# A change to a kernel

A Trainium2 kernel in Tile. Each change is traced through the code before it is run; then its result is given, and at the end why.

## The inputs

From the reference program:

~~~python
D_MODEL = 2048
BATCH = 1
SEQ = 512
DEPTH = 1
MIX_WIDTH = D_MODEL
ATTN_HEADS = 8
HEAD_DIM = 128
ATTN_WIDTH = ATTN_HEADS * HEAD_DIM
LRU_HEADS = 8
LRU_WIDTH = MIX_WIDTH - ATTN_WIDTH
LRU_BLOCK = LRU_WIDTH // LRU_HEADS
CONV_WIDTH = 4
LRU_C = 8.0
D_FF = 4 * D_MODEL
Q_BLOCK = 128
N_MOD = 6
IN_COLS = 3 * ATTN_WIDTH + 2 * LRU_WIDTH
EPS = 1e-6
kernel_name = "hymba_stickbreak_rglru_sqrelu_adaln"
_drawn_inputs = setup_inputs
def setup_inputs(seed: int = 0) -> dict:
    key = jax.random.key(seed)
    ks = jax.random.split(key, 24)
    f32 = jnp.float32
    nrm = lambda k, shape, s: jax.random.normal(k, shape, f32) * s
    u = jax.random.uniform(ks[11], (DEPTH, LRU_WIDTH), f32, 0.9, 0.999)
    a_base = u ** (1.0 / LRU_C)
    lru_lambda = jnp.log(a_base) - jnp.log1p(-a_base)
    return {
        "x": nrm(ks[0], (BATCH, SEQ, D_MODEL), 1.0),
        "c": nrm(ks[1], (BATCH, D_MODEL), 1.0),
        "w_ada": nrm(ks[2], (DEPTH, D_MODEL, N_MOD * D_MODEL), 0.5 * D_MODEL ** -0.5),
        "b_ada": nrm(ks[3], (DEPTH, N_MOD * D_MODEL), 0.02),
        "g_norm_mix": 1.0 + nrm(ks[4], (DEPTH, D_MODEL), 0.02),
        "w_in": nrm(ks[5], (DEPTH, D_MODEL, IN_COLS), D_MODEL ** -0.5),
        "w_conv": nrm(ks[6], (DEPTH, CONV_WIDTH, LRU_WIDTH), CONV_WIDTH ** -0.5),
        "b_conv": nrm(ks[7], (DEPTH, LRU_WIDTH), 0.02),
        "w_rg_a": nrm(ks[8], (DEPTH, LRU_HEADS, LRU_BLOCK, LRU_BLOCK), LRU_BLOCK ** -0.5),
        "b_rg_a": nrm(ks[9], (DEPTH, LRU_WIDTH), 0.02),
        "w_rg_x": nrm(ks[10], (DEPTH, LRU_HEADS, LRU_BLOCK, LRU_BLOCK), LRU_BLOCK ** -0.5),
        "b_rg_x": nrm(ks[12], (DEPTH, LRU_WIDTH), 0.02),
        "lru_lambda": lru_lambda,
        "g_attn_out": 1.0 + nrm(ks[13], (DEPTH, ATTN_WIDTH), 0.02),
        "g_lru_out": 1.0 + nrm(ks[14], (DEPTH, LRU_WIDTH), 0.02),
        "w_out": nrm(ks[15], (DEPTH, MIX_WIDTH, D_MODEL), MIX_WIDTH ** -0.5),
        "g_norm_mlp": 1.0 + nrm(ks[16], (DEPTH, D_MODEL), 0.02),
        "w_mlp_in": nrm(ks[17], (DEPTH, D_MODEL, D_FF), D_MODEL ** -0.5),
        "w_mlp_out": nrm(ks[18], (DEPTH, D_FF, D_MODEL), D_FF ** -0.5),
        "g_norm_final": 1.0 + nrm(ks[19], (D_MODEL,), 0.02),
    }
def setup_inputs(seed=0):
    import zlib
    import numpy as np
    out = dict(_drawn_inputs(seed))
    spreads = {}
    factors = {'g_norm_mix': 8.0,
     'b_conv': 4.353,
     'b_rg_a': 37.388,
     'b_rg_x': 30.725,
     'g_attn_out': 105.027,
     'g_lru_out': 111.875,
     'g_norm_mlp': 17.925,
     'g_norm_final': 24.5}
    for name, (base, spread) in spreads.items():
        noise = np.random.default_rng([zlib.crc32(name.encode()), seed]).standard_normal(out[name].shape)
        drawn = base * np.exp(spread * noise) if base else spread * noise
        out[name] = __import__('jax').numpy.asarray(drawn.astype(out[name].dtype))
    for name, factor in factors.items():
        out[name] = (out[name] * factor).astype(out[name].dtype)
    return out
~~~

## The kernel

This version passes the check below. Parts that the changes do not touch are left out, as marked.

~~~python
import itertools
import math
from contextlib import ExitStack
import concourse.bass as bass
import concourse.tile as tile
from concourse import bass_isa
from concourse import mybir
from concourse._compat import with_exitstack
F32 = mybir.dt.float32
F32R = mybir.dt.float32r
AF = mybir.ActivationFunctionType
ALU = mybir.AluOpType
PSUM = bass.MemoryType.PSUM
P = 128
S = 512
D = 2048
NK = D // P
HEADS = 8
AW = 1024
DFF = 8192
EPS = 1e-6
QSCALE = 128.0 ** -0.5
C_BADA = 0
C_GMIX = 96
C_GMLP = 112
C_GFIN = 128
C_GATT = 144
C_GLRU = 152
C_CONV = 160
C_BCONV = 192
C_BRA = 200
C_BRX = 208
C_LAM = 216
NPK = 224
SH1, SC1, GT1, SH2, SC2, GT2 = range(6)
URGENT = 150
EVAC = 88
PAD, SHIFT = 8, 16
BUFS = {"cb": 2, "a": 64, "ga": 2, "n": 5}
COLS = {
    "wr": 512, "wh": 512, "wl": 512, "x": 1024, "cb": 1024, "tt": 1280, "n": 512, "a": 512, "ga": 4,
    "raw": 1024, "ts": 1024, "w3": 768, "w4": 1024, "w5": 1024, "shift": SHIFT,
}
STAGES = {
    "front": ("left", {"wr": 4, "wh": 3, "wl": 3}),
    "rows": ("right", {"x": 4, "tt": 4}),
    "sums": ("right", {"ts": 2, "raw": 3, "w4": 4}),
    "mlp": ("left", {"shift": 1, "w5": 1, "w3": 6}),
}
BANKS = ["mm"] * 4 + ["z"] * 3 + ["o"]
BANKS2 = ["o"] + ["z"] * 3 + ["mm"] * 4
PBUFS = {"mm": 4, "z": 3, "o": 1}
@with_exitstack
def hybrid_layer_kernel(
    ctx: ExitStack,
    tc: tile.TileContext,
    xT: bass.AP,
    c: bass.AP,
    w_adaT: bass.AP,
    pk: bass.AP,
    w_in: bass.AP,
    w_rg: bass.AP,
    w_out: bass.AP,
    w_mlp_in: bass.AP,
    w_mlp_out: bass.AP,
    outT: bass.AP,
):
    nc = tc.nc
    sp = ctx.enter_context(tc.tile_pool(name="sp", bufs=1))
    region = {}
    pools, split_tag = {}, itertools.cycle(["w4"] * 4 + ["w5"])
    def stage(name):
        side, tags = STAGES[name]
        for tag in [t for t, (_, _, s) in pools.items() if s == side]:
            del pools[tag]
        region[side].close()
        pool = region[side].enter_context(tc.tile_pool(name=name, bufs=1, reuse_waits="tile", side=side))
        for tag, bufs in tags.items():
            pools[tag] = pool, bufs, side
            new(tag)
    pp = ctx.enter_context(tc.tile_pool(name="pp", bufs=1, space=PSUM))
    dp = ctx.enter_context(tc.tile_pool(name="dp", bufs=1, space=bass.MemoryType.DRAM))
    count = [0]
    def T(tag, dt=F32, cols=None):
        return new(next(split_tag) if tag == "w4" else tag, dt, cols)
    def new(tag, dt=F32, cols=None):
        count[0] += 1
        pool, bufs = (sp, BUFS[tag]) if tag in BUFS else pools[tag][:2]
        return pool.tile([P, cols or COLS[tag]], dt, tag=tag, name=f"{tag}_{count[0]}", bufs=bufs)
    def bank(tag):
        count[0] += 1
        return pp.tile([P, S], F32, tag=tag, name=f"ps_{tag}_{count[0]}", bufs=PBUFS[tag])
    def const(cols, name, dt=F32):
        return sp.tile([P, cols], dt, tag=name, name=name)
    act = nc.scalar.activation
    stt = nc.vector.scalar_tensor_tensor
    tt = nc.vector.tensor_tensor
    mm = nc.tensor.matmul
    def f32(ap):
        return ap.bitcast(F32)
    def low(out, full, high):
        tt(out=out, in0=full, in1=f32(high), op=ALU.subtract)
    def split(full, tag):
        h = T(tag, F32R)
        act(h, full, AF.Copy)
        lo = T(tag, F32R)
        low(lo, full, h)
        return h, lo
    vec = const(NPK, "vec")
    ones, ntri, nones_r = const(P, "ones"), const(P, "ntri", F32R), const(P, "nones_r", F32R)
    top = ctx.enter_context(tc.tile_pool(name="top", bufs=1, side="right"))
    cmask, eps, gm2 = const(P, "cmask"), const(1, "eps"), const(NK, "gm2")
    nspl, spe, shb = const(HEADS, "nspl"), const(HEADS, "spe"), const(2 * HEADS, "shb")
    mods, gm1, spl = (top.tile([P, n], F32, tag=t, name=t) for n, t in ((96, "mods"), (NK, "gm1"), (HEADS, "spl")))
    region |= {side: ctx.enter_context(ExitStack()) for side in ("right", "left")}
    new("ga")
    const(PAD, "pad")
    cb = [T("cb"), T("cb")]
    for tag in ("n", "a"):
        new(tag)
    stage("rows")
    stage("front")
    nc.scalar.dma_start(vec, pk)
    def col(base, j):
        return vec[:, base + j : base + j + 1]
    def triangles():
        nones = T("n", cols=P)
        nc.gpsimd.memset(nones, -1.0)
        ntri_f = T("n", cols=P)
        nc.gpsimd.affine_select(
            out=ntri_f, in_=nones, pattern=[[-1, P]], compare_op=ALU.is_ge, fill=0.0, base=0, channel_multiplier=1
        )
        nc.gpsimd.memset(cmask, 0.0)
        nc.gpsimd.affine_select(
            out=cmask, in_=cmask, pattern=[[1, P]], compare_op=ALU.is_gt, fill=-1e30, base=0, channel_multiplier=-1
        )
        act(ntri, ntri_f, AF.Copy)
        act(nones_r, nones, AF.Copy)
    nc.vector.memset(ones, 1.0)
    nc.vector.memset(eps, EPS)
    crow = T("tt")
    nc.sync.dma_start(crow[0:1, :1024], c[:, 1024:])
    nc.sync.dma_start(cb[0], c[:, :1024].broadcast_to([P, 1024]))
    act(cb[0], cb[0], AF.Silu)
    for i in range(2):
        v = slice(i * S, (i + 1) * S)
        ps = bank("mm")
        mm(ps, ones[0:1, :], crow[0:1, v], start=True, stop=True)
        act(cb[1][:, v], ps, AF.Silu)
    def later(ins):
        return tc.keep_in_program_order(ins)
    def mod(m, j):
        return mods[:, m * NK + j : m * NK + j + 1]
    class Rows:
        def __init__(self, *ms):
            self.todo = [(m * NK + j, q) for m in ms for j in range(NK) for q in range(2)]
            self.tiles = {}
        def load(self, n, tags):
            queue = nc.sync if tags is MID else nc.sync if tags is LATE else nc.sync
            for _ in range(n):
                if self.todo and tags:
                    i, q = self.todo.pop(0)
                    t = T(next(tags))[:, :1024]
                    later(queue.dma_start(t, w_adaT[i * P : (i + 1) * P, q * 1024 : (q + 1) * 1024]))
                    self.tiles[i, q] = t
        def row(self, m, j, tags, q=None):
            i = m * NK + j
            if q in (None, 0):
                self.ga = T("ga")
            for q_ in (0, 1) if q is None else (q,):
                if (i, q_) not in self.tiles:
                    self.load(2, tags)
                t = self.tiles.pop((i, q_))
                ins = stt(
                    out=t, in0=t, scalar=1.0, in1=cb[q_], op0=ALU.mult, op1=ALU.mult, accum_out=self.ga[:, q_ : q_ + 1],
                )
                if q is not None:
                    later(ins)
                del t
                if tags is not MID:
                    self.load(1, tags)
            if q != 0:
                stt(
                    out=mod(m, j), in0=self.ga[:, 0:1], scalar=self.ga[:, 1:2], in1=col(C_BADA, i), op0=ALU.add, op1=ALU.add,
                )
    rows, rows2 = Rows(SC1, SH1), Rows(GT1, SC2, SH2)
    MID = itertools.cycle(["x"])
    LATE = itertools.cycle(["x", "tt"])
    tags2 = [MID]
    def weights(src, tag=None, urgent=URGENT, pin=False):
        n = src.shape[-1] if len(src.shape) == 2 else src.shape[1] * src.shape[2]
        with tc.high_priority(offset=urgent):
            r = T("wr" if tag not in ("w3", "w4", "ts") else "raw")
            dst = r[:, :n] if len(src.shape) == 2 else r[:, :n].rearrange("p (a b) -> p a b", b=src.shape[2])
            dma = nc.sync.dma_start(dst, src)
            if pin:
                later(dma)
            if tag in ("w4", "ts"):
                both = T(tag, F32R)
                h, lo = both[:, :S], both[:, S : 2 * S]
            else:
                h, lo = T(tag or "wh", F32R), T(tag or "wl", F32R)
            act(h[:, :n], r[:, :n], AF.Copy)
            low(lo[:, :n], r[:, :n], h[:, :n])
        return h, lo
    class Half:
        def __init__(self, ap, tok):
            self.ap, self.tok = ap, tok
        def __getitem__(self, at):
            assert at[1] == self.tok
            return self.ap
    def mm3(out, wh, wl, ah, al, start, stop, pin=False, **kw):
        first = mm(out, wh, ah, start=start, stop=False, **kw)
        if pin:
            later(first)
        mm(out, wh, al, start=False, stop=False, **kw)
        mm(out, wl, ah, start=False, stop=stop, **kw)
    def blk(o):
        return slice(o * P, (o + 1) * P)
    class Lane:
        def __init__(self):
            self.queue, self.wait = [], 0.0
        def add(self, *gens):
            self.queue += gens
        def next(self):
            if not self.queue:
                return False
            try:
                self.wait += next(self.queue[0]) or 0.0
            except StopIteration:
                self.queue.pop(0)
            return True
        def run(self, dt):
            self.wait -= dt
            while self.wait <= 1e-6 and self.next():
                pass
            if not self.queue:
                self.wait = max(self.wait, 0.0)
        def drain(self):
            while self.next():
                pass
            self.wait = 0.0
    bg, bgl, bg2 = Lane(), Lane(), Lane()
    def tick(dt=1.0):
        for lane in (bg, bgl, bg2):
            lane.run(dt)
    def ending(load, step, ks, done, dt=0.5):
        w = [load(k) for k in ks]
        for o in range(4):
            for k, w_ in zip(ks, w):
                step(k, w_, [o])
            done(o)
            tick(dt)
    def group(banks, ks, src, operand, done, begun=(0, None)):
        def step(k, w, os=range(4)):
            for o in os:
                mm3(banks[o], w[0][:, blk(o)], w[1][:, blk(o)], *operand(k), k == ks[0], k == ks[-1])
        for i, k in enumerate(ks[:-2]):
            if i == begun[0] and begun[1]:
                begun[1]()
            step(k, weights(src(k)))
            tick()
        ending(lambda k: weights(src(k)), step, ks[-2:], done)
    def rnorm(*args):
        return list(rnorm_steps(*args))[1]
    def rnorm_steps(accs, n, ptag, tok=slice(0, S), r=None):
        m = T("n")[:, tok]
# ... lines 268 to 276 left out
        r = r_[:, tok]
        ins = act(r, ps, AF.Ln, bias=eps[:, 0:1], scale=1.0 / n)
        if ptag is None:
            later(ins)
        ins = nc.vector.tensor_scalar(out=m, in0=ps, scalar1=1.0 / n, scalar2=EPS, op0=ALU.mult, op1=ALU.add)
        if ptag is None:
            later(ins)
        act(r, r, AF.Exp, scale=-0.5)
        tt(out=m, in0=m, in1=r, op=ALU.mult)
# ... lines 286 to 288 left out
    def add_square(acc, src, tmp, first):
        if first:
            act(acc, src, AF.Square)
        else:
            act(tmp, src, AF.Square)
            tt(out=acc, in0=acc, in1=tmp, op=ALU.add)
    XR, XG = 3 * AW, 4 * AW
    acc = T("n")
    xs, xhl, hT = {}, {}, {}
    def load_x(k):
        xs[k] = T("a")
        with tc.high_priority(offset=XPRI):
            ins = nc.sync.dma_start(xs[k], xT[blk(k), :])
            if k == 0:
                later(ins)
        add_square(acc, xs[k], T("n"), k == 0)
    def prep1(k, tags):
        rows.row(SC1, k, tags)
        g = gm1[:, k : k + 1]
        stt(out=g, in0=mod(SC1, k), scalar=1.0, in1=col(C_GMIX, k), op0=ALU.add, op1=ALU.mult)
        h, lo = T("a", F32R), T("a", F32R)
        act(h, xs[k], AF.Copy, scale=g)
        stt(out=lo, in0=xs[k], scalar=g, in1=f32(h), op0=ALU.mult, op1=ALU.subtract)
        xhl[k] = h, lo
    def prep2(k):
        rows.row(SH1, k, EARLY)
        t = xs[k]
        stt(out=t, in0=t, scalar=gm1[:, k : k + 1], in1=r1, op0=ALU.mult, op1=ALU.mult)
        h, lo = T("a", F32R), T("a", F32R)
        act(h, t, AF.Identity, bias=mod(SH1, k))
        stt(out=lo, in0=t, scalar=mod(SH1, k), in1=f32(h), op0=ALU.add, op1=ALU.subtract)
        hT[k] = (h, lo)
    def copy(i, out, src):
        if i % 2:
            act(out, src, AF.Copy)
        else:
            nc.vector.tensor_copy(out, src)
    AHEAD, XPRI = 3, 42
    def weights1(k, halves=(0, 1)):
        return [weights(w_in[blk(k), XR + i * 512 : XR + (i + 1) * 512], tag="a", urgent=min(k * 28, URGENT), pin=True) for i in halves]
    RPRI = 250
    EARLY = itertools.cycle(["x", "tt"] * 3 + ["x"])
# ... lines 331 to 338 left out
    for k in range(NK):
        if k + 1 < NK:
# ... lines 341 to 344 left out
            if k + 3 == NK - 1:
                with tc.high_priority(offset=RPRI):
                    r1_gen = rnorm_steps([acc], D, None)
                    next(r1_gen)
            if k + 1 == NK - 1:
                with tc.high_priority(offset=RPRI):
                    r1 = next(r1_gen)
            prep1(k + 1, EARLY)
# ... lines 353 to 363 left out
    for o in range(8):
        t = T("a")
        act(t, banks[o], AF.Copy)
        xr_t.append(t)
    triangles()
    qk, vt, o_t = {}, {}, []
    src_qk = w_in[:, : 2 * AW].rearrange("k (a b) -> k a b", a=2)
    def src_v(k, h0, n):
        return w_in[blk(k), 2 * AW + h0 * P : 2 * AW + (h0 + n) * P]
    def qk_evac(bs, h0, os=range(4)):
        for b in os:
            h, lo = T("a", F32R), T("a", F32R)
            s = QSCALE if b < 2 else 1.0
            with tc.high_priority(offset=EVAC):
                act(h, bs[b], AF.Copy, scale=s)
                stt(out=lo, in0=bs[b], scalar=s, in1=f32(h), op0=ALU.mult, op1=ALU.subtract)
            qk[(b // 2, h0 + b % 2)] = (h, lo)
    def v_mm(bs, w, k, os=range(4)):
        (ah, al), (wh, wl) = hT[k], w
        for b in os:
            mm(bs[b], ah[:, blk(b)], wh, start=k == 0, stop=False)
            mm(bs[b], al[:, blk(b)], wh, start=False, stop=False)
            mm(bs[b], ah[:, blk(b)], wl, start=False, stop=k == NK - 1)
    v_tiles = {}
    def v_evac(bs, h0, os=range(4)):
        for b in os:
            c = slice(b % 2 * 256, b % 2 * 256 + 256)
            for p in range(2):
# ... lines 392 to 394 left out
                src = bs[b][:, p * 256 : p * 256 + 256]
                with tc.high_priority(offset=EVAC):
                    act(h[:, c], src, AF.Copy)
                    tt(out=lo[:, c], in0=src, in1=f32(h[:, c]), op=ALU.subtract)
                for hd in range(2):
# ... lines 400 to 411 left out
    def qk_group(h0, begun=(0, None)):
        bs = [bank("mm") for _ in range(4)]
        group(bs, range(NK), lambda k: src_qk[blk(k), :, h0 * P : (h0 + 2) * P], lambda k: hT[k], lambda o: qk_evac(bs, h0, [o]), begun)
    def v_group(h0):
        bs = [bank("mm") for _ in range(4)]
        load, step = lambda k: weights(src_v(k, h0, 4)), lambda k, w, os: v_mm(bs, w, k, os)
        for k in range(NK - 2):
            step(k, load(k), range(4))
            tick()
        ending(load, step, range(NK - 2, NK), lambda o: v_evac(bs, h0, [o]))
# ... lines 422 to 424 left out
    def lru_shift():
        e = spe
        lam = vec[:, C_LAM : C_LAM + HEADS]
        tc.keep_in_program_order(act(e, lam, AF.Abs))
        act(e, e, AF.Exp, scale=-1.0)
        act(e, e, AF.Ln, bias=1.0)
# ... lines 431 to 445 left out
        for o in range(HEADS):
            ins = mm(ps[:, 2 * o : 2 * o + 2], accb[:, blk(o)], ones[:, 0:2], start=True, stop=True)
            if o == 0:
                later(ins)
        nc.vector.tensor_copy(shb, ps[:, : 2 * HEADS])
        yield 1.0
# ... lines 452 to 465 left out
    def gates(o):
        y, t = conv_y[o], xr_t[o]
        hl = T("x", F32R)
        act(hl[:, :S], y, AF.Copy)
        low(hl[:, S:], y, hl[:, :S])
        wh, wl = weights(w_rg[blk(o), :])
# ... lines 472 to 500 left out
    def lru_out(o0):
        for o in range(o0, o0 + 4):
            act(xg_t[o], xg_t[o], AF.Gelu_apprx_tanh)
        yield 1.0
        for o in range(o0, o0 + 4):
            g = xg_t[o]
            tt(out=g, in0=conv_y[o], in1=g, op=ALU.mult)
            add_square(acc_l, g, T("n"), o == 0)
            yield 1.0
    acc_a = T("n")
    AT = {0: (0, 0), 1: (1, 0), 3: (1, 384), 2: (2, 0)}
    TB = [(0, 512), (512, 512), (1024, 256)]
    def cols(j, t0):
        b, off = AT[j]
        return slice(off + t0 - P * j, off + S - P * j)
    def tcols(j, t0):
        b, off = AT[j]
        return slice(TB[b][0] + off + t0 - P * j, TB[b][0] + off + S - P * j)
    def scores(hd):
        (qh, ql), (kh, kl) = qk[(0, hd)], qk[(1, hd)]
        zb = [bank("z") for _ in range(3)]
        for j in (0, 1, 3, 2):
            out = zb[AT[j][0]][:, cols(j, P * j)]
            mm3(
                out, kh[:, blk(j)], kl[:, blk(j)], qh[:, P * j :], ql[:, P * j :], j != 3, False, pin=j == 0,
                skip_group_check=True,
            )
# ... lines 528 to 536 left out
        nh, nl = T("tt", F32R), T("tt", F32R)
        with tc.high_priority(offset=EVAC):
            act(nh, e, AF.Copy)
            low(nl, e, nh)
        return zb, nh, nl
    def shares(zb, nh, nl):
        pin = True
        for part in (nh, nl):
            for j, i in ((j, i) for j in (0, 1, 3, 2) for i in range(j, 4)):
                st = ntri if i == j else nones_r
                ins = mm(
                    zb[AT[j][0]][:, cols(j, P * i)], st, part[:, tcols(i, P * i)], start=False,
                    stop=i == 3 and part is nl, skip_group_check=True,
                )
                if pin:
                    later(ins)
                pin = False
        w = T("tt")
        for b, (o, n) in enumerate(TB):
            act(w[:, o : o + n], zb[b][:, :n], AF.Exp)
        wh, wl = T("tt", F32R), T("tt", F32R)
        act(wh, w, AF.Copy)
        low(wl, w, wh)
        return w, wh, wl
    def values(hd, w, wh, wl):
        ob = bank("o")
        for j in range(4):
            vh, vl = vt[(hd, j)]
            c = tcols(j, P * j)
            mm3(ob[:, P * j :], vh, vl, wh[:, c], wl[:, c], j == 0, j == 3, pin=j == 0)
        o = T("a")
        act(o, ob, AF.Copy)
        add_square(acc_a, o, w[:, :S], hd == 0)
        o_t.append(o)
# ... lines 571 to 585 left out
    def adas(m):
        for j in range(NK):
            if tags2[0] is MID:
                rows2.row(m, j, MID)
                yield pace[0]
            else:
                for q in range(2):
                    rows2.row(m, j, LATE, q)
                    yield pace[0] / 2
        ready.add(m)
    pace = [3.2]
    def ensure(m):
        while m not in ready:
            assert bg2.next()
    mixed = {}
    def mix(k, src, gcol, r):
        stt(out=src, in0=src, scalar=gcol, in1=r, op0=ALU.mult, op1=ALU.mult)
        mixed[k] = split(src, "a")
    def attn_mix():
        r_a = rnorm([acc_a], AW, None)
        yield 2.0
        for o in range(HEADS):
            mix(o, o_t[o], col(C_GATT, o), r_a)
            yield 1.6
    def lru_mix():
        r_l = rnorm([acc_l], AW, None)
        yield 0.93
        for o in range(HEADS):
            mix(HEADS + o, xg_t[o], col(C_GLRU, o), r_l)
            yield 0.42
    def xg_group(o0, tags):
        bs = [bank(t) for t in tags]
        def evac(b):
            t = T("a")
            copy(b, t, bs[b])
            xg_t[o0 + b] = t
        group(bs, range(NK), lambda k: w_in[blk(k), XG + o0 * P : XG + (o0 + 4) * P], lambda k: hT[k], evac)
    bgl.add(lru_shift(), *[conv(o) for o in range(4)])
    bg.add(pair(0))
    qk_group(2)
    bg.drain()
    bg.add(pair(2))
    bg2.add(adas(GT1), adas(SC2), adas(SH2))
    v_group(4)
    bg.drain()
    pace[0] = 1.6
    def recurrence():
        pace[0] = 3.2
        bgl.add(*[gates(o) for o in range(4)], scans(range(4)), *[conv(o) for o in range(4, 8)])
    qk_group(4, (8, recurrence))
    bg.add(pair(4))
    qk_group(6, (8, lambda: bgl.add(*[gates(o) for o in range(4, 8)], scans(range(4, 8)))))
    bg.drain()
    bg.add(pair(6))
    xg_group(0, BANKS[:4])
    bg.drain()
    bgl.drain()
    bg.add(attn_mix())
    bgl.add(lru_out(0))
    tags2[0] = LATE
    rows2.load(5, LATE)
    xg_group(4, BANKS[4:])
    bg.drain()
    bgl.add(lru_out(4))
    bgl.add(lru_mix())
    x1 = {}
    acc1 = T("n")
    ALL = slice(0, S)
    def product(bs, src, operand, ks, tok, first=None, last=None, held=None, keep=None, each=None, part=None, urgent=URGENT):
        first = ks[0] if first is None else first
        last = ks[-1] if last is None else last
        w = {}
        def chunk(bs, k, os=range(4)):
            (wh, wl), (ah, al) = w[k], operand(k)
            for o in os:
                mm3(
                    bs[o][:, tok], wh[:, blk(o)], wl[:, blk(o)], ah[:, tok], al[:, tok], k == first, k == last,
                    skip_group_check=True,
                )
        for k in ks:
            if held is not None and k in held:
                wh, wl = held[k]
            else:
                wh, wl = weights(src(k), keep and keep.get(k), urgent)
                if keep and k in keep:
                    held[k] = (wh, wl)
            w[k] = wh, wl
            if each is None:
                chunk(bs, k)
                tick()
        if each is not None:
            for o in range(len(bs)):
                for i, k in enumerate(ks):
                    part(o, i)
                    chunk(bs, k, [o])
                    tick(0.25)
                each(o)
    def out_src(g):
        return lambda k: w_out[blk(k), g * 512 : (g + 1) * 512]
    def out_evac(outs, g, tok, held=None):
        for o in range(4):
            k = g * 4 + o
            if k not in x1:
                x1[k] = T("a")
            if held:
                xr_ = held[o // 2][:, o % 2 * S : (o % 2 + 1) * S]
            else:
                xr_ = T("n")
                nc.sync.dma_start(xr_[:, tok], xT[blk(k), tok])
            t = x1[k][:, tok]
            stt(out=t, in0=outs[o], scalar=mod(GT1, k), in1=xr_[:, tok], op0=ALU.mult, op1=ALU.add)
            add_square(acc1[:, tok], t, xr_[:, tok], k == 0)
    A_, L_ = list(range(HEADS)), list(range(HEADS, NK))
    mx = lambda k: mixed[k]
    b0, b1 = [bank(t) for t in BANKS[:4]], [bank(t) for t in BANKS[4:]]
    pace[0] = 2.2
    product(b0, out_src(0), mx, A_, ALL, 0, NK - 1)
    product(b1, out_src(1), mx, A_, ALL, 0, NK - 1)
    bgl.drain()
    pace[0] = 2.2
    product(b0, out_src(0), mx, L_, ALL, 0, NK - 1)
    ensure(GT1)
    out_evac(b0, 0, ALL)
    product(b1, out_src(1), mx, L_, ALL, 0, NK - 1)
    out_evac(b1, 1, ALL)
    b0 = [bank(t) for t in BANKS[:4]]
    product(b0, out_src(2), mx, A_, ALL, last=NK - 1)
    ensure(SC2)
    ensure(SH2)
    stage("sums")
    product(b0, out_src(2), mx, L_, ALL, first=0)
    out_evac(b0, 2, ALL)
    stage("mlp")
    stt(
        out=gm2, in0=mods[:, SC2 * NK : (SC2 + 1) * NK], scalar=1.0, in1=vec[:, C_GMLP : C_GMLP + NK],
        op0=ALU.add, op1=ALU.mult,
    )
    KP = NK // 2
    NG = DFF // 512
    HT = 256
    A, B = slice(0, HT), slice(HT, S)
    q_ = lambda i: slice(i * HT, (i + 1) * HT)
    raw_h, raw_l, fin, fin2, half2, other, sums_ = {}, {}, {}, {}, {}, {}, {}
    partD = [dp.tile([P, 6 * S], F32, name=f"part_{g}") for g in range(NG)]
    sumD = [dp.tile([P, 4 * S], F32, name=f"sum_{g}") for g in range(NG)]
    LAST = NG - 4, NG - 3
    p21D = [dp.tile([P, 2 * S], F32, name=f"p21_{g}") if g in LAST else None for g in range(NG)]
    x1D = [dp.tile([P, S], F32, name=f"x1_{k}") for k in range(NK)]
    x2D = [dp.tile([P, S], F32, name=f"x2_{k}") for k in range(4)]
    def prep_a(r2):
        for k in PAIRED:
            j, c = k % KP, k // KP
            if c == 0:
                fin[j], raw_h[j], raw_l[j] = T("a"), T("a", F32R), T("a", F32R)
            t = T("n")[:, :HT]
            stt(out=t, in0=x1[k][:, A], scalar=gm2[:, k : k + 1], in1=r2[:, A], op0=ALU.mult, op1=ALU.mult)
            h = raw_h[j][:, q_(c)]
            act(h, t, AF.Identity, bias=mod(SH2, k))
            act(fin[j][:, q_(c)], t, AF.Identity, bias=mod(SH2, k))
            stt(out=raw_l[j][:, q_(c)], in0=t, scalar=mod(SH2, k), in1=f32(h), op0=ALU.add, op1=ALU.subtract)
            yield 0.7
    def prep_b(r2):
        for k in BACK:
            j, c = k % KP, k // KP
            if c == 0:
                fin2[j] = T("a")
            t = T("n")[:, :HT]
            stt(out=t, in0=x1[k][:, B], scalar=gm2[:, k : k + 1], in1=r2[:, B], op0=ALU.mult, op1=ALU.mult)
            hl = T("a", F32R)
            act(hl[:, q_(0)], t, AF.Identity, bias=mod(SH2, k))
            act(fin2[j][:, q_(c)], t, AF.Identity, bias=mod(SH2, k))
            stt(out=hl[:, q_(1)], in0=t, scalar=mod(SH2, k), in1=f32(hl[:, q_(0)]), op0=ALU.add, op1=ALU.subtract)
            (half2 if c else other)[j] = hl
            yield 0.8
    def sums():
        for j in range(KP)[::-1]:
            f1, f2 = fin[j], fin2[j]
            s12, s34 = T("n"), T("n")
            tt(out=s12[:, q_(0)], in0=f2[:, q_(0)], in1=f2[:, q_(1)], op=ALU.subtract)
            tt(out=s34[:, q_(0)], in0=f1[:, q_(0)], in1=f2[:, q_(0)], op=ALU.subtract)
            tt(out=s12[:, q_(1)], in0=s12[:, q_(0)], in1=f1[:, q_(0)], op=ALU.subtract)
            tt(out=s34[:, q_(1)], in0=f1[:, q_(1)], in1=s12[:, q_(1)], op=ALU.add)
            sums_[j] = [split(t, "a") for t in (s12, s34)]
            yield 3.0 if j > 4 else 1.0
    def norm3(tok, prep, ptag):
        yield 5.0
        rnorm([acc1], D, ptag, tok, r2)
        yield 0.5
        yield from prep(r2)
    def in_src(f0):
        return lambda k: w_mlp_in[blk(k), f0 : f0 + 512]
    def keep_parts(g, r11, r12, r22, r21, dt=1.0):
        for n, r in enumerate((r11, r12, r22, r21)):
            if g:
                act(r, r, AF.Relu)
            act(r, r, AF.Square)
            if n < 3 or p21D[g]:
                for i, t in enumerate(split(r, "a")):
                    dst = (
                        partD[g].rearrange("p (b f i t) -> p b f i t", b=2, f=3, i=2)[:, :, n, i, :] if n < 3
                        else p21D[g].rearrange("p (b i t) -> p b i t", b=2, i=2)[:, :, i, :]
                    )
                    nc.gpsimd.dma_start(dst, f32(t).rearrange("p (b t) -> p b t", b=2))
            yield dt
        dst = sumD[g].rearrange("p (b n t) -> p b n t", b=2, n=4)
        s1, s2 = T("a"), T("a")
        for n, (out, i0, i1, op) in enumerate((
            (s1, r21, r22, ALU.subtract), (s2, s1, r11, ALU.subtract), (r11, r11, r21, ALU.subtract),
            (r12, r12, s2, ALU.add),
        )):
            tt(out=out, in0=i0, in1=i1, op=op)
            nc.gpsimd.dma_start(dst[:, :, n, :], out.rearrange("p (b t) -> p b t", b=2))
            yield dt
    def hold_parts(g, r11, r12, r22, r21):
        out = {}
        for n, r in (("11", r11), ("12", r12), ("22", r22), ("21", r21)):
            act(r, r, AF.Relu)
            act(r, r, AF.Square)
            if n != "21":
                out[n] = split(r, "a")
            yield 0.8
        s1, s2 = T("a"), T("a")
        for n, o, i0, i1, op in (
            ("s1", s1, r21, r22, ALU.subtract), ("s2", s2, s1, r11, ALU.subtract), ("s3", r11, r11, r21, ALU.subtract),
            ("s4", r12, r12, s2, ALU.add),
        ):
            tt(out=o, in0=i0, in1=i1, op=op)
            if n == "s1":
                out[n] = split(s1, "a")
                yield 0.8
            elif n == "s4":
                for n, o in (("s2", s2), ("s3", r11), ("s4", r12)):
                    out[n] = split(o, "a")
                    yield 0.8
        for b in range(2):
            pairs[2 * g + b] = {n: tuple(t[:, q_(b)] for t in ts) for n, ts in out.items()}
    def relu_half(bs):
        rs = T("a"), T("a")
        for r, b in zip(rs, bs):
            act(r, b, AF.Relu)
        return rs
    PAIRED = [k for j in range(KP) for k in (j, j + KP)]
    BACK = [k for j in range(KP)[::-1] for k in (j, j + KP)]
    def halves(bs):
        return [b[:, q_(i)] for b in bs for i in range(2)]
    def half_product(bs, src, operand, ks, held, keep={}):
        for k in ks:
            wh, wl = held[k] if k in held else weights(src(k), keep.get(k, "w4"))
            if k in keep:
                held[k] = wh, wl
            ah, al = operand(k)
            for o, out in enumerate(halves(bs)):
                mm3(
                    out, wh[:, blk(o)], wl[:, blk(o)], ah, al, k == ks[0] and o % 2 == 0, k == ks[-1],
                    skip_group_check=True,
                )
            tick()
    def mixed_half(tok):
        return lambda k: [t[:, tok] for t in mixed[k]]
    def h2_half(tok):
        def of(k):
            j, c = k % KP, k // KP
            if tok.start == 0:
                return raw_h[j][:, q_(c)], raw_l[j][:, q_(c)]
            side = half2 if c else other
            while j not in side:
                assert bg.next()
            return side[j][:, q_(0)], side[j][:, q_(1)]
        return of
    r2 = T("n")
    order = A_ + L_
    x3 = [T("ts") for _ in range(2)]
    for i, t in enumerate(x3):
        nc.sync.dma_start(
            t.rearrange("p (b t) -> p b t", b=2),
            xT[(12 + 2 * i) * P : (14 + 2 * i) * P, :].rearrange("(b p) t -> p b t", p=P),
        )
    b2 = [bank("z") for _ in range(2)]
    held = {}
    half_product(b2, out_src(3), mixed_half(A), order, held, dict(zip(order[8:], ["w3"] * 3 + ["w4"] * 5)))
    out_evac(halves(b2), 3, A, x3)
    b2 = [bank("mm") for _ in range(2)]
    for k in range(12):
        nc.gpsimd.dma_start(x1D[k], x1[k])
    bg.add(norm3(A, prep_a, "o"))
    half_product(b2, out_src(3), mixed_half(B), order[::-1], held)
    bg.drain()
    with tc.high_priority(offset=URGENT):
        out_evac(halves(b2), 3, B, x3)
    for k in range(12, NK):
        nc.gpsimd.dma_start(x1D[k], x1[k])
    b2 = [bank("z"), bank("mm")]
    bg.add(norm3(B, prep_b, "z"), sums())
    held = {}
    half_product(b2, in_src(0), h2_half(A), PAIRED, held, dict(zip(PAIRED[6:], ["w3"] * 3 + ["ts"] * 2 + ["w4"] * 5)))
    r11, r12 = relu_half(b2)
    b2 = [bank("o"), bank("mm")]
    half_product(b2, in_src(0), h2_half(B), BACK, held)
    r21, r22 = relu_half(b2)
    bg.add(keep_parts(0, r11, r12, r22, r21, 0.7))
    SETW, SETE = 200, 330
    def operands(src):
        with tc.high_priority(offset=SETW):
            r = T("raw")
            nc.sync.dma_start(r.rearrange("p (c f) -> p c f", c=2), src)
            t = T("ts")
            tt(
                out=t[:, : 2 * HT].rearrange("p (a b) -> p a b", a=2),
                in0=r[:, HT : 3 * HT].rearrange("p (a b) -> p a b", a=2),
                in1=r[:, q_(0)].unsqueeze(1).broadcast_to([P, 2, HT]), op=ALU.add,
            )
            h, lo = T("w3", F32R), T("w3", F32R)
            act(h, r[:, HT:], AF.Copy)
            tt(out=t[:, q_(2)], in0=t[:, q_(0)], in1=r[:, q_(2)], op=ALU.add)
            tt(out=t[:, q_(3)], in0=t[:, q_(2)], in1=r[:, q_(3)], op=ALU.add)
            low(lo, r[:, HT:], h)
            out = {n: (h[:, q_(i)], lo[:, q_(i)]) for i, n in enumerate(("11", "22", "21"))}
            h, lo = T("w4", F32R), T("w4", F32R)
            act(h, t, AF.Copy)
            low(lo, t, h)
            for i, n in enumerate(("t1", "t3", "t2", "t4")):
                out[n] = h[:, q_(i)], lo[:, q_(i)]
        return out
    PRODUCTS = [("11", "11"), ("s2", "t2"), ("12", "21"), ("s3", "t3"), ("s1", "t1"), ("s4", "22"), ("22", "t4")]
    turn = itertools.cycle(["z"] * 3 + ["mm"] * 4 + ["o"])
    loaded = [None]
    def strassen(src, acts, after=None, pre=None, before=None, js=range(8)):
        bs = [bank(next(turn)) for _ in PRODUCTS]
        if pre:
            n, ts = pre
            with tc.high_priority(offset=SETE):
                for b, t in zip(bs, ts):
                    act(b, t, AF.Copy)
                for b, t in zip(bs[5:], load_pre(n, (5, 6), nc.scalar)):
                    act(b, t, AF.Copy)
        if before:
            loaded[0] = before()
        for j in js:
            w, a = operands(src(j)), acts(j)
            for b, (an, wn) in zip(bs, PRODUCTS):
                (ah, al), (wh, wl) = a[an], w[wn]
                for i in range(2):
                    out, st = b[:, q_(i)], j == js[0] and i == 0 and not pre
                    kw = dict(skip_group_check=True)
                    mm(out, wh[:, blk(i)], ah, start=st, stop=False, **kw)
                    mm(out, wh[:, blk(i)], al, start=False, stop=False, **kw)
                    mm(out, wl[:, blk(i)], ah, start=False, stop=j == js[-1], **kw)
            if after:
                after(j)
            tick()
        return bs
    def combine(bs, c, u, u2, u3):
        p1, p6, p2, p7, p5, p3, p4 = bs
        act(c, p1, AF.Copy)
        tt(out=u2, in0=p6, in1=c, op=ALU.add)
        tt(out=c, in0=p2, in1=c, op=ALU.add)
        tt(out=u3, in0=p7, in1=u2, op=ALU.add)
        tt(out=u, in0=p5, in1=u3, op=ALU.subtract)
        tt(out=u2, in0=p5, in1=u2, op=ALU.subtract)
        tt(out=u2, in0=p3, in1=u2, op=ALU.add)
        tt(out=u3, in0=p4, in1=u3, op=ALU.add)
        return c, u2, u, u3
    def acts_in(j):
        while j not in sums_:
            assert bg.next()
        rh, rl, (s12, s34) = raw_h[j], raw_l[j], sums_[j]
        return {
            "11": (rh[:, q_(0)], rl[:, q_(0)]), "12": (rh[:, q_(1)], rl[:, q_(1)]),
            "22": (half2[j][:, q_(0)], half2[j][:, q_(1)]),
            "s1": (s12[0][:, q_(0)], s12[1][:, q_(0)]), "s2": (s12[0][:, q_(1)], s12[1][:, q_(1)]),
            "s3": (s34[0][:, q_(0)], s34[1][:, q_(0)]), "s4": (s34[0][:, q_(1)], s34[1][:, q_(1)]),
        }
    pairs, loaded_s = {}, {}
    def load_pair(p):
        g, b = p // 2, p % 2
        ts = [T("a", F32R) for _ in range(3)]
        for f, t in enumerate(ts):
            nc.sync.dma_start(f32(t), partD[g][:, (b * 3 + f) * S : (b * 3 + f + 1) * S])
        ss = [T("a", F32R) for _ in range(2)]
        for i, t in enumerate(ss):
            nc.sync.dma_start(f32(t), sumD[g][:, (b * 2 + i) * S : (b * 2 + i + 1) * S])
        loaded_s[p] = ss
        pairs[p] = {n: (t[:, q_(0)], t[:, q_(1)]) for n, t in zip(("11", "12", "22"), ts)}
    def split_pair(p):
        for i, t in enumerate(loaded_s.pop(p)):
            h = T("a", F32R)
            act(h, f32(t), AF.Copy)
            low(t, f32(t), h)
            for n in range(2):
                pairs[p][f"s{2 * i + n + 1}"] = h[:, q_(n)], t[:, q_(n)]
    def acts_out(q):
        p = ORDER[q]
        while p not in pairs:
            assert bg.next()
        return pairs[p]
    NO, NP = 4, DFF // 256
    parts = [
        (0, range(8)), (1, range(8)), (2, range(8)), (3, range(16)), (2, range(8, 16)), (1, range(8, 16)), (0, range(8, 24)),
        (1, range(16, 24)), (2, range(16, 24)), (3, range(16, 28)), (0, range(24, NP)), (1, range(24, NP)), (2, range(24, NP)),
    ]
    final = range(28, NP)
    ORDER = [28, 29, 0, 1, 2, 3, 30, 31] + list(range(4, 28))
    sets = [p for _, ps in parts for p in ps]
    todo = {}
    for q, p in enumerate(ORDER):
        if p < NP - 4:
            use = sets.index(q)
            todo.setdefault(use - 7 - q % 8 + q % 8 * 3 // 2, []).append((load_pair, p))
            todo.setdefault(use - 2, []).append((split_pair, p))
    at = itertools.count(-8)
    def after_set():
        for f, p in todo.get(next(at), []):
            f(p)
    LEAD, row = 3, ["n"]
    def ada_late(m):
        def load(i):
            t = T(row[0])
            tc.keep_in_program_order(nc.sync.dma_start(t, w_adaT[(m * NK + i // 4) * P : (m * NK + i // 4 + 1) * P, i % 4 * S : (i % 4 + 1) * S]))
            return t
        ts = [load(i) for i in range(LEAD)]
        for i in range(4 * NK):
            t, q = ts.pop(0), i % 4
            if i + LEAD < 4 * NK:
                ts.append(load(i + LEAD))
            yield pace[0]
            if q == 0:
                ga = T("ga")
            stt(
                out=t, in0=t, scalar=1.0, in1=cb[q // 2][:, q % 2 * S : (q % 2 + 1) * S], op0=ALU.mult, op1=ALU.mult,
                accum_out=ga[:, q : q + 1],
            )
# ... lines 1017 to 1025 left out
    for g in range(1, NG):
# ... lines 1027 to 1029 left out
        bs = strassen(lambda j: w_pair[j][:, :, g * 512 : (g + 1) * 512], acts_in, last, js=range(KP)[:: -1 if g == 1 else 1])
        with tc.high_priority(offset=SETE):
            r = [T("a") for _ in range(4)]
            q11, q12, q22, q21 = combine(bs, *r)
            rs = q12, q11, q21, q22
        bg.add((keep_parts if g < NG - 2 else hold_parts)(g, *rs))
    row[0] = "a"
    prodD = [[dp.tile([P, S], F32, name=f"prod_{n}_{i}") for i in range(7)] for n in range(NO)]
# ... lines 1038 to 1040 left out
    def load_pre(n, js, queue=nc.gpsimd):
        ts = [T("n") for _ in js]
        for t, j in zip(ts, js):
            queue.dma_start(t, prodD[n][j])
        return ts
    def quarters(n, q11, q12, q22, q21):
        for i in range(2):
            for q, o, tok in ((q11, 2, A), (q12, 0, A), (q22, 0, B), (q21, 2, B)):
                yield n * 4 + o + i, tok, q[:, q_(i)]
    yD = [dp.tile([P, S], F32, name=f"y_{i}") for i in range(4)]
    p21 = {}
    nxt = None
    def load_x2(ks, src):
        for k in ks:
            x2[k] = T("a")
            nc.gpsimd.dma_start(x2[k], src[k])
    for i, (n, ps) in enumerate(parts):
        seen = {m for m, _ in parts[: i + 1]}
        left = [m for m, _ in parts[i + 1 :]]
        def before():
            if left and left[0] in seen:
                return left[0], load_pre(left[0], range(5))
        def after(p, n=n, early=(ps[4],) if n not in left and n < NO - 1 else ()):
            after_set()
            if p in early:
                load_x2(range(n * 4, n * 4 + 4), x1D)
            if i == len(parts) - 1 and p == ps[5]:
                load_x2(range(12, NK), x1D)
        src = lambda q: w_blocks[ORDER[q] // 2][ORDER[q] % 2][:, :, n * 512 : (n + 1) * 512]
        bs = strassen(src, acts_out, after, nxt, before, ps)
        nxt = loaded[0]
        if n not in left:
            ensure(GT2)
            cs = [T("cb"), T("cb")]
            qs = [t[:, j * S : (j + 1) * S] for t in cs for j in range(2)]
            with tc.high_priority(offset=SETE):
                qs = combine(bs, *qs)
            if n == NO - 1:
                for q, d in zip(qs, yD):
                    nc.gpsimd.dma_start(d, q)
                continue
            if acc2 is None:
                acc2 = T("a")
            with tc.high_priority(offset=SETW):
                for k, tok, q in quarters(n, *qs):
                    t = x2[k][:, tok]
                    stt(out=t, in0=q, scalar=mod(GT2, k), in1=t, op0=ALU.mult, op1=ALU.add)
                for k, q in zip(range(n * 4, n * 4 + 4), qs):
                    add_square(acc2, x2[k], q, k == 0)
                    if n == 0:
                        nc.gpsimd.dma_start(x2D[k], x2[k])
        else:
            with tc.high_priority(offset=SETE):
                for j, b in enumerate(bs):
                    t = T("a")
# ... lines 1096 to 1098 left out
    NF = DFF // P
# ... lines 1100 to 1102 left out
    ys = [T("n") for _ in range(4)]
    for t, d in zip(ys, yD):
        nc.sync.dma_start(t, d)
    for k, tok, q in quarters(NO - 1, *ys):
        act(b4[k % 4][:, tok], q, AF.Copy)
    for p in final:
        t = T("a", F32R)
# ... lines 1110 to 1112 left out
    def hid_half(tok):
        def of(f):
            p, c = f // 4 * 2 + f % 2, f // 2 % 2
            h, lo = pairs[p][("11", "12")[c]] if tok.start == 0 else pairs[p]["22"] if c else p21[p]
            return Half(h, tok), Half(lo, tok)
        return of
    def outp_src(g):
        return lambda k: w_mlp_out[blk(k), g * 512 : (g + 1) * 512]
    def mlp_evac(bs, k0, tok, os=None):
        for o in range(len(bs)) if os is None else os:
            k = k0 + o
            t = x2[k][:, tok]
            stt(out=t, in0=bs[o][:, tok], scalar=mod(GT2, k), in1=t, op0=ALU.mult, op1=ALU.add)
    rp = {}
    def square(tok, k):
        q = T("ts" if k < 14 else "cb")
        act(q[:, tok], x2[k][:, tok], AF.Square)
        sq[k] = q
    def sums(tok, k):
        if k == 11:
            rp[tok.start] = bank("z")
        mm(rp[tok.start][:, tok], ones, sq[k][:, tok], start=k == 11, stop=k == NK - 1)
    sq = {11: acc2}
    def norm4(tok):
        rnorm(None, D, rp[tok.start], tok, rf)
        yield 1.0
        for k in range(NK):
            t = x2[k][:, tok]
            stt(out=t, in0=t, scalar=col(C_GFIN, k), in1=rf[:, tok], op0=ALU.mult, op1=ALU.mult)
            (nc.scalar if k % 2 else nc.sync).dma_start(outT[blk(k), tok], t)
            yield 0.7
    held = {}
    tags = ["w4"] * 3 + ["w3"] * 2 + ["w4"] * 2 + ["w3"]
    product(b4, outp_src(3), hid_half(A), last, A, -1, -1, held=held, keep=dict(zip(last, tags)))
    mlp_evac(b4, 12, A)
    for k in range(12, NK):
        square(A, k)
    def part(o, i):
        if o == 0 and i == 3:
            for k in range(11, NK):
                sums(A, k)
            bg.add(norm4(A))
        if o > 0 and i == 3:
            sums(B, 10 + o)
    def each(o):
        mlp_evac(b4, 12, B, [o])
        square(B, 12 + o)
# ... lines 1160 to 1165 left out
TABLES = [
# ... lines 1167 to 1173 left out
def place_tables(nc):
    block = max(nc.main_func.blocks, key=lambda b: len(b.instructions))
    special = set().union(*(fs for _, fs in TABLES))
    todo = list(block.instructions)
    uses = [(n, i.func) for n, i in enumerate(todo) if i.opcode == "Activation" and i.func in special]
    at, done, before = 0, {}, -1
# ... lines 1180 to 1184 left out
        before = uses[at - 1][0]
# ... lines 1186 to 1193 left out
    for x in out:
        if isinstance(x, tuple):
            x = nc.scalar.preload_act_table_set(x[1]).ins
        made.append(x)
    names = {x.name for x in made if x.opcode == "LoadActFuncSet"}
    for b in nc.main_func.blocks:
        if b is not block and any(i.name in names for i in b.instructions):
# ... lines 1201 to 1219 left out
def kernel(**inputs):
# ... lines 1221 to 1224 left out
    from concourse.bass_utils import run_bass_kernel_spmd as _run
    nc = _bacc.Bacc("TRN2", target_bir_lowering=False, num_devices=1)
    arrays, args = {}, []
    for name, a in _layout(inputs).items():
        a = _np.ascontiguousarray(a)
        arrays[f"in_{name}_dram"] = a
        args.append(nc.dram_tensor(f"in_{name}_dram", a.shape, _mybir.dt.from_np(a.dtype), kind="ExternalInput").ap())
    args.append(nc.dram_tensor("out_0_dram", (D, S), F32, kind="ExternalOutput").ap())
    with _tile.TileContext(nc) as tc:
        hybrid_layer_kernel(tc, *args)
    place_tables(nc)
# ... lines 1236 to 1238 left out
~~~

## The check

Each version is built for the chip and then run in the instruction-level simulator with its race detector on. The run must end, and the outputs must be finite and agree with the reference within bounds. A version can fail by a data race, a semaphore race, a deadlock, NaN or inf, wrong values, a read of memory that it has not written, or a refusal by the build. The simulator fills memory that was never written with NaN and refuses most reads of bytes that still belong to an earlier tile. Tile gives a tile its slot at its first write; tiles of one tag take their slots in the order in which the code first writes them, while other ready work may be reordered; a deadlock over slots is found when the kernel is built. The race detector takes semaphore waits and drains, with what follows from them, as order. Queue order serves between TensorE's matmuls and transposes, except in the row-tile case below; on another engine it does not order a compute instruction's write after an earlier compute instruction's read, whatever the distance. It also counts as data races, when nothing orders them, two engines on one PSUM bank and 32-partition quadrant, reads included; two matmuls from different row tiles of one tiling mode into one bank and quadrant; and two Pool instructions in which different Q7 cores both read or both write the same 16 partitions, the cores being counted from each operand's start partition. A wait on an engine's compute instruction covers its earlier compute instructions. Most reads of SBUF or PSUM bytes last written under another tensor's name are refused, padding included.

## Change 1, to the kernel above

~~~diff
--- before.py
+++ after.py
@@ -100,9 +100,11 @@
         return ap.bitcast(F32)
     def low(out, full, high):
         tt(out=out, in0=full, in1=f32(high), op=ALU.subtract)
-    def split(full, tag):
+    def split(full, tag, late=False):
         h = T(tag, F32R)
-        act(h, full, AF.Copy)
+        ins = act(h, full, AF.Copy)
+        if late:
+            tc.keep_in_program_order(ins)
         lo = T(tag, F32R)
         low(lo, full, h)
         return h, lo
@@ -720,6 +722,7 @@
         out=gm2, in0=mods[:, SC2 * NK : (SC2 + 1) * NK], scalar=1.0, in1=vec[:, C_GMLP : C_GMLP + NK],
         op0=ALU.add, op1=ALU.mult,
     )
+    SETW, SETE = 200, 330
     KP = NK // 2
     NG = DFF // 512
     HT = 256
@@ -765,8 +768,8 @@
             tt(out=s34[:, q_(0)], in0=f1[:, q_(0)], in1=f2[:, q_(0)], op=ALU.subtract)
             tt(out=s12[:, q_(1)], in0=s12[:, q_(0)], in1=f1[:, q_(0)], op=ALU.subtract)
             tt(out=s34[:, q_(1)], in0=f1[:, q_(1)], in1=s12[:, q_(1)], op=ALU.add)
-            sums_[j] = [split(t, "a") for t in (s12, s34)]
-            yield 3.0 if j > 4 else 1.0
+            sums_[j] = [split(t, "a", late=j < 3) for t in (s12, s34)]
+            yield 3.0 if j > 2 else 2.0
     def norm3(tok, prep, ptag):
         yield 5.0
         rnorm([acc1], D, ptag, tok, r2)
@@ -821,8 +824,9 @@
             pairs[2 * g + b] = {n: tuple(t[:, q_(b)] for t in ts) for n, ts in out.items()}
     def relu_half(bs):
         rs = T("a"), T("a")
-        for r, b in zip(rs, bs):
-            act(r, b, AF.Relu)
+        with tc.high_priority(offset=SETE):
+            for r, b in reversed(list(zip(rs, bs))):
+                tc.keep_in_program_order(act(r, b, AF.Relu))
         return rs
     PAIRED = [k for j in range(KP) for k in (j, j + KP)]
     BACK = [k for j in range(KP)[::-1] for k in (j, j + KP)]
@@ -883,7 +887,6 @@
     half_product(b2, in_src(0), h2_half(B), BACK, held)
     r21, r22 = relu_half(b2)
     bg.add(keep_parts(0, r11, r12, r22, r21, 0.7))
-    SETW, SETE = 200, 330
     def operands(src):
         with tc.high_priority(offset=SETW):
             r = T("raw")
~~~

### Trace

1. The diff, hunk by hunk.
   - `split(full, tag, late=False)` can pin its first ScalarE copy with `tc.keep_in_program_order`. Tiles and shapes stay the same.
   - `SETW, SETE = 200, 330` moves up, above `KP`.
   - `sums()` pins the splits for j < 3, and its pacing changes from `3.0 if j > 4 else 1.0` to `3.0 if j > 2 else 2.0`. This touches tags `n` (5 slots) and `a` (64 slots) and lane `bg`.
   - `relu_half` raises priority, writes its second tile first, and pins both activations. This touches two `a` tiles and two PSUM banks.
   - The old definition of `SETW, SETE` is removed.

2. Names. Does `relu_half` read `SETE` before it is bound? The new assignment stands right after the `gm2` instruction, and the first call is `r11, r12 = relu_half(b2)`, much later in the same function. `operands` and the combine loop read the same two values. Both names are bound in time.

3. `relu_half` operands. `reversed(list(zip(rs, bs)))` gives (r12, bs[1]) and then (r11, bs[0]). Each is an fp32 ScalarE read of PSUM into SBUF, which is legal, since the Trainium skill's PSUM page lists ScalarE as a reader. The return is still `rs`, so r11 still holds bs[0]. Each bank's readers follow its last matmul through the tile dependency. Slots are handed out in the order r12, r11, which changes no contents. No wrong value comes from the reversal.

4. Pins. Could the pinned copy in `split` wait on something behind it? It reads s12 or s34, which VectorE writes earlier in the code, and writes an `a` tile. The pinned ScalarE work of earlier phases is long past by then (the `Ln` in `rnorm_steps` when `ptag is None`, `Abs` in `lru_shift`), and the pinned Relus of `relu_half` come before the copy in the code. The pin itself asks only for the order the code already has. What remains is whether the `a` and `n` slots allow that order, and that depends on pacing.

5. Pacing of `bg`, new version. `Lane.run` subtracts 1 per tick and advances while `wait <= 1e-6`, so an event at cumulative time t runs on the first tick n ≥ t. The lane is empty with wait 0 after `bg.drain()`, then gets `norm3(B, prep_b, "z"), sums()`.
   - `norm3` starts at 0, calls `rnorm` at 5.0, and starts `prep_b` at 5.5. The 16 steps of 0.8 run from 5.5 to 17.5, and the generator ends at 18.3.
   - `sums` j=7 runs at 18.3, j=6 at 21.3, j=5 at 24.3, j=4 at 27.3, j=3 at 30.3 (tick 31). j=2 is due at 33.3.
   - The two `half_product` calls give 16 + 16 = 32 ticks. So j=2, 1, 0 are not traced when the second `relu_half` runs. `bg.add(keep_parts(0, ..., 0.7))` queues behind them.
   - Forcing in `h2_half(B)`: j=7 is prepared by tick 7 and j=0 by tick 18. It is needed only near tick 31, so nothing is forced there.

6. Strassen for g=1. `js=range(KP)[::-1]` gives 7, 6, ..., 0, with one tick after each: ticks 33 to 40.
   - j=2 of `sums` runs at tick 34 (33.3), j=1 at tick 36 (35.3), j=0 at tick 38 (37.3). The generator ends at 39.3.
   - `acts_in(2)` comes before tick 38, `acts_in(1)` before 39 and `acts_in(0)` before 40, so each finds its entry and its `while j not in sums_` does not advance the lane.
   - `keep_parts(0)` therefore begins only at tick 40, the last of g=1. It does n=0 (39.3) and possibly n=1, due at 40.0 within rounding.
   - The old pacing gave j=4 at 27.3, then j=3, 2, 1, 0 at 28.3 to 31.3, and `keep_parts(0)` from 32.3. Its eight steps of 0.7 ended with 37.2, at tick 38, before the combine of g=1.
   
   Is that lost lead harmless? The `a` slots decide.

7. Slots of `a`, `BUFS = {"cb": 2, "a": 64, ...}`. Tiles that `acts_in` reads in every g from 1 to 15:
   - `raw_h`: 8
   - `raw_l`: 8
   - `half2`: 8
   - `sums_`: 8 j × 2 splits × 2 tiles = 32

   That is 56, none releasable before g=15's reads. The `fin`, `fin2` and `other` tiles are past their last reads and are not counted. Eight slots remain.
   - r11, r12, r21, r22 of g=0 take 4, making 60.
   - At tick 40 the n=0 split takes 2 (62). If n=1 runs too, it takes 2 more (64). Each split tile is freed once its `low` and its DMA to `partD[0]` have finished.
   - Then `r = [T("a") for _ in range(4)]` and `combine(bs, *r)` for g=1 write four tiles. Split tiles release in time, so these obtain slots: 56 + 4 + 4 = 64, with every slot held.

8. What comes next on `a`? `bg.add(keep_parts(1, ...))` queues behind the rest of `keep_parts(0)`, whose next new tile is the `h` of `split(r, "a")` for n=1 or n=2. It needs a 65th slot. Who could free one?
   - The r tiles of g=0: r21 and r22 are read by `(s1, r21, r22, ALU.subtract)`, and r11, r12 by the lines after it. `s1, s2 = T("a"), T("a")` are new `a` tiles, first written after those splits. None of the four is released before `h` is written.
   - The r tiles of g=1: these are read by `keep_parts(1)`, whose splits and sums are again new `a` tiles, later in the code than `h`.
   - The 56: their last reads are in g=15. Each g writes four fresh `a` tiles in its combine. Those are behind `h` in the tag's order too, and the seven product banks must be evacuated through them for matmuls to go on.
   
   So `h` waits for a release that itself lies behind `h`.

9. Can reordering save it? The combine of g=1 could help by writing its four tiles after `keep_parts(0)` finishes, but tiles of one tag are first written in code order, and the combine is traced ahead of the n=2 split. `SETE` priority does not change that order. The DMAs to `partD` free only split tiles, which step 7 already counted as free.

10. Unseen lines. Parts of `ada_late` and three lines at the top of the `for g` loop are left out. The printed `strassen` ticks once per j and `after` is `last`, defined unseen. An unseen drain there would change the count, but printed `keep_parts` at dt 1.0 fits exactly eight ticks on its own, so no drain is needed for the passing version. Other `a` users in unseen lines could only raise the total.

11. Tag `n`. `sums` and the `ada_late` loads (3 ahead plus one in use) share its slots. With s12 and s34 that would want six of five slots, but the `stt` that frees the oldest row tile does not depend on s34, so ready work can run ahead. This one resolves without a cycle on the printed lines.

12. Weighing. Renaming, reversal, pins and engine legality all close. The slower pacing of `sums` moves `keep_parts(0)` behind the combine of g=1, leaving 56 + 4 + 4 = 64 tiles of `a` live, with the next split needing one more that only later work can release. This holds on every schedule that respects the tag's order, and it is met while the kernel is built. The forecast is a deadlock over slots of `a`.

Verdict before the run: it deadlocks (chance of passing: 8 in 100).

### Result

The version deadlocked.

~~~text
DeadlockException: Deadlock detected!
Tile a_1671_8145 (needed by I-8146, InstActivation from kernel.py::105) is waiting for a slot of tag 'a' of pool 'sp' (bufs=64); all of that tag's slots are held by a_1395_6587, a_1396_6588, a_1400_6612, a_1401_6613, a_1407_6654, a_1408_6655, a_1414_6684, a_1415_6685, a_1423_6731, a_1424_6732, a_1430_6761, a_1431_6762, a_1437_6791, a_1438_6792, a_1446_6838, a_1447_6839, a_1473_7006, a_1481_7037, a_1491_7085, a_1500_7132, a_1507_7162, a_1516_7209, a_1523_7239, a_1524_7243, a_1525_7244, a_1532_7282, a_1535_7304, a_1536_7306, a_1537_7308, a_1538_7310, a_1541_7354, a_1542_7356, a_1543_7358, a_1544 [cut]
Tile ps_o_1737_8616 (needed by I-8642, InstMatmult from kernel.py::933) is waiting for a slot of tag 'o' of pool 'pp' (bufs=1); all of that tag's slots are held by ps_o_1658_8081.
Tile ps_z_1738_8617 (needed by I-8648, InstMatmult from kernel.py::933) is waiting for a slot of tag 'z' of pool 'pp' (bufs=3); all of that tag's slots are held by ps_z_1659_8082, ps_z_1660_8083, ps_z_1661_8084.
Tile ps_mm_1741_8620 (needed by I-8666, InstMatmult from kernel.py::933) is waiting for a slot of tag 'mm' of pool 'pp' (bufs=4); all of that tag's slots are held by ps_mm_1662_8085, ps_mm_1663_8086, ps_mm_1664_8087, ps_mm_1736_8615.
Tile w3_1767_8806 (needed by I-8808, InstActivation from kernel.py::901) is waiting for a slot of tag 'w3' of pool 'mlp' (bufs=6); all of that tag's slots are held by w3_1745_8626, w3_1746_8627, w3_1753_8686, w3_1754_8687, w3_1761_8748, w3_1762_8749.
Tile w4_1764_8755 (needed by I-8757, InstTensorTensor from kernel.py::102) is waiting for a slot of tag 'w4' of pool 'sums' (bufs=4); all of that tag's slots are held by w4_1747_8632, w4_1748_8633, w4_1755_8692, w4_1756_8693.
Tile ts_1773_8865 (needed by I-8866, InstTensorTensor from kernel.py::895) is waiting for a slot of tag 'ts' of pool 'sums' (bufs=2); all of that tag's slots are held by ts_1760_8746, ts_1766_8804.
[cut]
~~~

## Trying a fix

Step 8 found it. a_1671, needed by I-8146 at line 105, is the split copy; banks 1658 to 1664 belong to g=2. Held a_1524 and a_1525 are g=0's r11 and r12. The holder list is cut. keep_parts(0) must be traced wholly before g=1's combine.

~~~diff
--- before.py
+++ after.py
@@ -1032,4 +1032,6 @@
         last = (lambda j: after_set()) if g == NG - 1 else None
         bs = strassen(lambda j: w_pair[j][:, :, g * 512 : (g + 1) * 512], acts_in, last, js=range(KP)[:: -1 if g == 1 else 1])
+        if g == 1:
+            bg.drain()
         with tc.high_priority(offset=SETE):
             r = [T("a") for _ in range(4)]
~~~

The drain places the remaining splits, s1 and s2 of keep_parts(0) ahead of the four combine tiles, as in the passing version. Before combine, 56 + 4 + 2 leaves two slots, and the old r tiles can then be released. The new pacing and pins stay. The remaining risk is tag n, where sums and the ada_late rows share five slots, partly in left-out lines; its unpinned stt can still run first, so a pass is likely. Chance of passing: 84 in 100.

The patched version passed the check.

The pass confirms that, with every remaining step of `keep_parts(0)` traced before g=1's `combine`, tag `a` finds its slots; the patched version was not run on a chip. The patch cures the fault and keeps the pins, the reversal and the pacing of `sums()`. It gives up the spread of those steps over g=2's ticks. "must be traced wholly" is too strong: the splits and the first writes of `s1` and `s2` suffice, since what follows writes in place.

## Why change 1 failed

The case turns on the stated slot order: tiles of one tag are first written in the order in which the code writes them, so neither priority nor reordering lets a later tile of tag `a` free a slot for an earlier one. Before the change, `sums()` ended at 32.3, and the eight steps of `keep_parts(0)` were traced by tick 38, ahead of g=1's `combine`.

On a chip. The build stops while the instructions are being ordered, so no program exists and nothing reaches a chip.

The trace in hindsight. Steps 5 to 8 decided it: the lane's times, the 56 + 4 + 4 count, and the missing 65th slot. The result bears on step 7's "If n=1 runs too" and step 8's "n=1 or n=2": a_1671 follows six `operands` tiles after g=2's banks, which fits n=2 at 40.7, with n=1 done at 40.0. Step 10 took `last` as unseen. The context of the patch prints it: it is `None` for g=1, so it holds no drain there. Step 11 rested on the partly unseen `ada_late`; the printed part of the message names no tile of tag `n`, and the patched version passed with the same pacing of `sums()`.

To carry over. When the pacing of a background generator changes, recompute at which tick the work queued behind it first writes its tiles. Compare that with the foreground writes of the same tag, and count the slots whose release lies behind them.
